# A change to a kernel

A Trainium2 kernel in raw Bass. Each change is traced through the code before it is run; then its result is given, and at the end why.

## The inputs

From the reference program:

~~~python
D_MODEL = 1024
BATCH = 1
SEQ = 256
DEPTH = 2
N_META = 16
GRID_W = 64
GLA_HEADS = 4
GLA_DK = 64
GLA_DV = 128
GLA_KEY = GLA_HEADS * GLA_DK
GLA_VAL = GLA_HEADS * GLA_DV
GLA_RANK = 16
GLA_TAU = 16.0
CHUNK = 64
ATT_HEADS = 8
ATT_KV_HEADS = 2
HEAD_DIM = 64
ATT_Q = ATT_HEADS * HEAD_DIM
ATT_KV = ATT_KV_HEADS * HEAD_DIM
Q_BLOCK = 128
ROPE_THETA = 10000.0
D_FF = 2816
EPS = 1e-6
IN_SIZES = (GLA_KEY, GLA_KEY, GLA_VAL, GLA_VAL, GLA_RANK, GLA_RANK,
            ATT_Q, ATT_KV, ATT_KV, D_MODEL, D_MODEL)
D_IN = sum(IN_SIZES)
SPLIT_POINTS = tuple(int(s) for s in np.cumsum(IN_SIZES)[:-1])
POOL_WINDOWS = (2, 4, 8, 16)
N_POOL_GROUPS = len(POOL_WINDOWS)
POOL_GROUP_DIM = D_MODEL // 8
POOL_DIM = N_POOL_GROUPS * POOL_GROUP_DIM
N_HEADS = D_MODEL // 128
QK_NOPE = 64
QK_ROPE = 32
V_DIM = 64
Q_LORA = 384
KV_LORA = 256
ATTN_DIM = N_HEADS * V_DIM
D_FF_2 = 4 * D_MODEL
N_MOD = 6
IN_SPLITS = (POOL_DIM, Q_LORA, KV_LORA, QK_ROPE, D_MODEL, D_MODEL)
def setup_inputs(seed=0):
    out = dict(first_inputs(seed))
    for name, value in second_inputs(seed + 1).items():
        if name != "x":
            out[name + "_2"] = value
    return out
def setup_inputs(seed=0):
    import zlib
    import numpy as np
    out = dict(_drawn_inputs(seed))
    spreads = {}
    factors = {'gla_b2': 3.128,
     'gla_gn': 6.023,
     'q_norm': 8.0,
     'k_norm': 8.0,
     'b_merge': 8.0,
     'final_norm': 2.754,
     'ln1_g_2': 8.0,
     'ln2_g_2': 4.576,
     'b_ada_2': 2.669,
     'q_norm_g_2': 8.0,
     'kv_norm_g_2': 8.0,
     'pool_scale_2': 8.0,
     'final_g_2': 2.82}
    for name, (base, spread) in spreads.items():
        noise = np.random.default_rng([zlib.crc32(name.encode()), seed]).standard_normal(out[name].shape)
        drawn = base * np.exp(spread * noise) if base else spread * noise
        out[name] = __import__('jax').numpy.asarray(drawn.astype(out[name].dtype))
    for name, factor in factors.items():
        out[name] = (out[name] * factor).astype(out[name].dtype)
    return out
~~~

## The kernel

This version passes the check below. Parts that the changes do not touch are left out, as marked.

~~~python
from collections import namedtuple
from contextlib import ExitStack
import numpy as np
import concourse.bass as bass
from concourse import mybir
F32 = mybir.dt.float32
F32R = mybir.dt.float32r
I32 = mybir.dt.int32
ACT = mybir.ActivationFunctionType
ALU = mybir.AluOpType
AX = mybir.AxisListType.X
P = 128
L = 2
D = 1024
KD = D // P
META = 16
SEQ = 256
T = META + SEQ
N = SEQ
# ... lines 20 to 24 left out
GLA_H, GLA_DK, GLA_DV, CHUNK = 4, 64, 128, 64
TILES = [(0, META), (META, P), (META + P, P)]
CHUNKS = [(0, 0, META)] + [(1 + i // 2, 64 * (i % 2), CHUNK) for i in range(4)]
# ... lines 28 to 56 left out
TA, TB, TN = slice(0, T), slice(META, T), slice(0, N)
# ... lines 58 to 64 left out
def stream(x, kk, cols):
    if isinstance(x, Lying):
        past = x.at + x.turn * (kk % 2)
        return x.tile[:, kk, cols.start + past:cols.stop + past]
    return x[:, kk, cols]
# ... lines 70 to 75 left out
def streams(c, stage):
    hi, lo = {"h": (c.h_hi, c.h_lo), "a": (c.a_hi, c.a_lo), "b": (c.b_hi, c.b_lo), "y": (c.y_hi, c.y_lo)}.get(stage[0], (c.xn_hi, c.xn_lo))
# ... lines 78 to 81 left out
def weight_stream():
    blocks, units, first, at = [], [], {}, 0
    def block(widths):
# ... lines 85 to 91 left out
    def ffn(l, f):
        first["gu", l, f] = len(units)
        for _ in range(2 * FG):
            block([1024, 1024])
        first["dn", l, f] = len(units)
        for _ in range(8):
            block([1408, 1408])
    for l in range(L):
        ffn(l, 0)
        first["mix", l] = len(units)
        for _ in range(MIX1):
            block([1024, 1024])
        ffn(l, 1)
    for l in range(L):
        first["mix2", l] = len(units)
        for widths in M2_UNITS:
            block(widths)
        first["ff1", l] = len(units)
        for _ in range(16):
            block([1024, 1024])
        first["ff2", l] = len(units)
        for _ in range(16):
            block([1024, 1024])
# ... lines 115 to 121 stand in the diff
    "cleared", "pooled", "last_scaled",
]
class Marks:
    def __init__(self, nc, ctx, known):
        self.sem = {n: ctx.enter_context(nc.semaphore(n)) for n in SEMAPHORES}
        self.count = dict.fromkeys(SEMAPHORES, 0)
        self.known, self.value = known, {}
    def up(self, name, key=None, by=1):
        self.count[name] += by
        if key is not None:
            assert (name, key) not in self.value, (name, key)
            self.value[name, key] = self.count[name]
        return self.sem[name], by
    def at(self, name, key):
        return self.sem[name], self.known[name, key] if self.known else 1
    def newest(self, name):
        assert self.count[name] > 0, name
        return self.sem[name], self.count[name]
class Chip:
    def __init__(self, nc, ctx, args):
        self.nc, self.arg = nc, args
        self.bank = [ctx.enter_context(nc.psum_tensor(f"bank{i}", [P, 512], F32)) for i in range(8)]
# ... lines 144 to 157 left out
        self.full, self.gate = sb("full", [P, 2, T]), sb("gate", [P, 2, T])
        self.raw = [sb("raw_a", [P, RAW_W]), sb("raw_b", [P, RAW_W])]
        self.all_hi = sb("w_hi", [P, 4, UNIT_W], F32R, 256, 192)
        self.vb = nc.alloc_sbuf_tensor_at("vb", [P, 3, P], F32, offset=place - 4 * 3 * P)
        self.lt = nc.alloc_sbuf_tensor_at("lt", [P, 3, P], F32, offset=place - 4 * (UNIT_W + 3 * P))
        self.all_lo = sb("w_lo", [P, 4, UNIT_W], F32R, 256, 192)
        self.w_hi, self.w_lo = ([a[:, u, :] for u in range(4)] for a in (self.all_hi, self.all_lo))
# ... lines 165 to 170 left out
        self.v1, self.bada, self.half = sb("v1", [P, V1_ALL]), sb("bada", [P, L, 48]), sb("half", [P, 20])
# ... lines 172 to 176 left out
        self.c_rows, self.ada_raw = sb("c_rows", [P, D]), sb("ada_raw", [P, 2 * D])
# ... lines 178 to 244 left out
    return at if at in (4, 5) else (2, 3, 0, 1)[at - 6] if 5 < at < 10 else at % 4 if at < 22 else (at + 1) % 4
def gate_of(at):
    return at - 10 if at < 12 else at - 14 if at < 22 else at - 15
def f_of(c, n, cols=TN):
    return (c.full, c.gate)[n // 2 % 2][:, n % 2, cols]
def weights_of(c, u):
    w = UNITS[u][2]
    if u in (4, 5):
        return c.early[u - 4]
    return c.w_hi[u % 4][:, 0:w], c.w_lo[u % 4][:, 0:w]
def raw_of(c, u):
# ... lines 256 to 267 stand in the diff
    return (c.full, c.gate, c.sq_pair, c.gate)[i]
def both_ways(c, j):
    return (c.full, c.gate)[j][:, 0, :]
def finish(chains, place):
    for _, end, chain in chains:
        if end == place:
            for _ in chain:
                pass
def step(chains, place):
    for begin, _, chain in chains:
        if place >= begin:
            next(chain, None)
def sync_program(c, k):
    sp, arg = c.nc.sync, c.arg
    ada_after, vectors_after = {}, {}
    for l in range(L):
        for f in range(2):
            b = UNITS[FIRST["gu", l, f]][0]
            ada_after[b + 3 if l or f else b + 4] = (l, f, 0)
            for j in range(1, FG):
                ada_after[b + 2 * j + 5] = (l, f, j)
            ada_after[b + 26] = (l, f, FG)
        if l + 1 < L:
            vectors_after[UNITS[FIRST["dn", l, 1]][0] + 1] = l + 1
    def load(n):
        col, first, count = BLOCKS[n]
        w = sum(UNITS[first + i][2] for i in range(count))
# ... lines 295 to 302 stand in the diff
        elif (l, f) == (0, 0):
            sp.wait_ge(k.sem["w_lo"], BLOCKS[2][1] + BLOCKS[2][2])
        else:
            sp.wait_ge(*k.at("sum_mm", ("ffn", l, f)))
        if j == 0 and (f or l == 0):
            sp.dma_start(c.c_rows[:, :], arg["c_rows"]).then_inc(*k.up("c_in", (l, f), by=16))
        at = (f * 12 + j) * 2 * D
        sp.dma_start(c.ada_raw[:, :], arg["ada_w"][l, :, at:at + 2 * D]).then_inc(*k.up("ada_in", (l, f, j), by=16))
    def load_vectors1(l):
        if l:
            sp.wait_ge(*k.at("x_lo", ("g", "ffn", l - 1, 1, KD - 1)))
            sp.dma_start(c.v1[:, :], arg["vec1"][l]).then_inc(*k.up("vec_in", (1, l), by=16))
# ... lines 315 to 335 stand in the diff
            sp.dma_start(c.cst[:, 0:C_FIRST], arg["const"][:, 0:C_FIRST]).then_inc(*k.up("ones_in", 0, by=16))
        if n == 3:
            load_small()
        if n == 8:
            sp.dma_start(c.cst[:, C_FIRST:], arg["const"][:, C_FIRST:]).then_inc(*k.up("table_in", by=16))
            sp.dma_start(c.msk[:, :, :], arg["masks"].rearrange("p (d t) -> p d t", d=2)).then_inc(*k.up("table_in", by=16))
            sp.dma_start(c.v2[:, :, :], arg["vec2"].rearrange("l p n -> p l n")).then_inc(*k.up("table_in", "all", by=16))
# ... lines 343 to 346 left out
    sp.wait_ge(*k.at("scaled", ("final", 0)))
    sp.dma_start(arg["out"][:, 0:2, :], c.xg[:, 0:2, :]).then_inc(*k.up("out_done", by=16))
    sp.wait_ge(*k.at("last_scaled", "final"))
    sp.dma_start(arg["out"][:, 6:8, :], c.xg[:, 6:8, :]).then_inc(*k.up("out_done", "sp", by=16))
    sp.wait_ge(*k.at("out_done", "sp"))
    sp.wait_ge(*k.at("out_done_act", "act"))
def gpsimd_program(c, k):
# ... lines 354 to 357 left out
    pool.wait_ge(*k.at("fn_v", ("xg", KD - 1)))
# ... lines 359 to 361 left out
def tensor_program(c, k):
    pe, bank, cst = c.nc.tensor, c.bank, c.cst
    free = [[] for _ in range(8)]
    def take(b):
        for name, key in free[b]:
# ... lines 367 to 369 left out
        pe.matmul(o, wh, xh, start=start, stop=False)
        pe.matmul(o, wl, xh, start=False, stop=False)
        return pe.matmul(o, wh, xl, start=False, stop=stop)
    def weights(u):
        pe.wait_ge(k.sem["w_lo"], u + 1)
        return weights_of(c, u)
# ... lines 376 to 378 left out
    def tile(u, b, cols, xh, xl, k_tiles=KD, rows=P):
        take(b)
        wh, wl = weights(u)
        for kk in range(k_tiles):
            s = slice(kk * rows, (kk + 1) * rows)
            m = product(bank[b][0:rows, cols], wh[:, s], wl[:, s], stream(xh, kk, cols), stream(xl, kk, cols), kk == 0, kk == k_tiles - 1)
        end_unit(u, m)
    def first_units(xh, xl, stage):
        for b in range(4):
            take(b)
# ... lines 389 to 405 stand in the diff
        take(b0)
        take(b0 + 1)
        wa, wb = weights(u), weights(u + 1)
        for kk in range(KD):
            pe.wait_ge(*k.at("x_hi", (*stage, kk)))
            s = slice(kk * P, (kk + 1) * P)
            for b, (wh, wl) in enumerate((wa, wb)):
                o = bank[b0 + b][:, cols]
                pe.matmul(o, wh[:, s], stream(xh, kk, cols), start=kk == 0, stop=False)
                pe.matmul(o, wl[:, s], stream(xh, kk, cols), start=False, stop=False)
                if b == 0:
                    pe.wait_ge(*k.at("x_lo", (*stage, kk)))
                m = pe.matmul(o, wh[:, s], stream(xl, kk, cols), start=False, stop=kk == KD - 1)
                if kk == KD - 1:
# ... lines 420 to 440 left out
    def half_tiles(u, bs, cols, xh, xl, ready=()):
# ... lines 442 to 461 left out
    def norm_sum(b, cols, key):
        n = cols.stop - cols.start
        take(b)
        pe.wait_ge(*k.at("sums", (key if key != ("ln1", 0) else "fn", KD - 1)))
        if key == ("ffn", 0, 0):
            pe.wait_ge(*k.at("ones_in", 0))
# ... lines 468 to 471 left out
    def ffn(l, f):
        u, stage, cols = FIRST["gu", l, f], ("ffn", l, f), LIVE[l] if f else TA
        to, (hh, hl) = packed(cols), streams(c, ("h", l, f))
# ... lines 475 to 482 left out
        for g in range(4):
            for half in range(2):
                for j in range(2):
# ... lines 486 to 489 left out
                    if g == 0 and j == 0:
                        pe.wait_ge(*k.at("x_lo", ("h", l, f, FG - 2 + half, 1)))
# ... lines 492 to 498 left out
    def log_gates(l):
        take(4)
        pe.wait_ge(*k.at("x_lo", ("lr", l)))
        xh, xl = streams(c, ("mix", l))
        for kk in range(KD):
# ... lines 504 to 516 left out
    def gla(l):
        pe.wait_ge(*k.at("gla_v", ("la", l, 2)))
        for d in range(2):
            for p in range(2):
# ... lines 521 to 537 left out
                for s, ch in enumerate(ORDER[d][:SUMS[l][d]]):
                    t, po, _ = CHUNKS[ch]
# ... lines 540 to 685 left out
    def mixer(l):
        u0, stage, live = FIRST["mix", l], ("mix", l), LIVE[l]
        leading_units(u0, TA, TA, stage)
        chains = [(3, 6, log_gates(l)), (7, 34, gla(l)), (8, 38, attention(l))]
        for u in range(50):
# ... lines 691 to 709 left out
            elif u < 42:
# ... lines 711 to 714 left out
                xh, xl = streams(c, ("b" if branch_b else "a", l))
# ... lines 716 to 729 left out
    def ff(l):
        u, stage = FIRST["ff1", l], ("ff", l)
# ... lines 732 to 739 left out
        for g in range(4):
            for half in range(2):
                for part in range(2):
                    for j in range(2):
# ... lines 744 to 747 left out
                        if g == 0 and part == 0 and j == 0:
                            pe.wait_ge(*k.at("x_lo", ("f", l, 16 * half + 15)))
# ... lines 750 to 756 left out
    def latent_sum(l, name, squares):
        pe.wait_ge(*k.at("sums", (name, l)))
# ... lines 759 to 847 left out
    def mixer2(l):
        u0, stage = FIRST["mix2", l], ("ln1", l)
# ... lines 850 to 855 left out
        for at in range(47):
# ... lines 857 to 878 left out
            elif at < 39:
# ... lines 880 to 882 left out
                elif at < 35:
# ... lines 884 to 888 left out
            else:
                b = (at - 39) % 4
                if at == 39:
                    tiles_as_ready(u, 0, TN, c.y2_hi, c.y2_lo, ("y2", l))
                elif at > 40:
                    tile(u, b, TN, c.y2_hi, c.y2_lo)
                free[b] = [("tile_v", ("res2", l, at - 39))]
# ... lines 896 to 902 stand in the diff
        if l == 0:
            pe.wait_ge(*k.at("table_in", "all"))
        mixer(l)
        ffn(l, 1)
    for l in range(L):
        mixer2(l)
        ff(l)
    take(7)
    pe.wait_ge(*k.at("sums", ("final", KD - 2)))
    pe.matmul(bank[7][:, TN], c.ones, c.sumsq[:, TB], start=True, stop=False)
    pe.wait_ge(*k.at("square_a", ("final", KD - 1)))
    pe.matmul(bank[7][:, TN], c.ones, c.sq2[:, TN], start=False, stop=True).then_inc(*k.up("sum_mm", "final"))
def scalar_program(c, k):
    nc, bank, cst = c.nc, c.bank, c.cst
    act = nc.scalar
    def load_table(table_set):
        act.add_instruction(mybir.InstLoadActFuncSet(name=nc.get_next_instruction_name(), act_func_set_id=table_set))
    def split_hi(u):
# ... lines 921 to 928 stand in the diff
        assert k.count["w_hi"] == u + 1
    def inverse_root(dst, src, scale, line, key):
        act.activation(dst, src, ACT.Ln, bias=c.eps, scale=scale).then_inc(*k.up(line))
        act.wait_ge(*k.newest(line))
        act.activation(dst, dst, ACT.Exp, scale=-0.5).then_inc(*k.up(line, key))
    def root_of_mean(b, cols, key):
        act.wait_ge(*k.at("sum_mm", key))
        inverse_root(c.rstd[:, cols], bank[b][:, 0:cols.stop - cols.start], 1.0 / D, "rstd", key)
    def square(m, cols, key):
        if m > 2:
            act.wait_ge(*k.at("sums", (key, m - 2)))
        dst = (c.sq, c.sq2)[m % 2][:, 0:cols.stop - cols.start] if m else c.sumsq[:, cols]
        act.activation(dst, c.x[:, m, cols], ACT.Square).then_inc(*k.up("square_a", (key, m)))
    def before_norm(stage, kk, gain, cols, to):
        hi = stream(streams(c, stage)[0], kk, to)
        act.activation(hi, c.x[:, kk, cols], ACT.Copy, scale=gain[:, kk:kk + 1]).then_inc(*k.up("x_hi", ("g", *stage, kk)))
    def normalised(stage, cols, to, held):
# ... lines 946 to 948 left out
        for kk in range(KD):
            f, hi = c.full[:, kk % 2, 0:to.stop - to.start], stream(streams(c, stage)[0], kk, to)
# ... lines 951 to 953 left out
            else:
                act.wait_ge(k.sem["unit_done"], held)
            act.activation(hi, f, ACT.Copy).then_inc(*k.up("x_hi", (*stage, kk)))
            if kk == 4:
                split_hi(held + 2)
    def norm_scale(stage, held):
# ... lines 960 to 963 left out
        else:
            root_of_mean(7, LIVE[stage[1]] if stage[0] == "ffn" and stage[2] else TA if stage[0] == "ffn" else TB, stage)
    def two_norms(stage):
        act.wait_ge(*k.at("sum_mm", stage))
        inverse_root(c.rstd2[:, :], bank[7][:, 0:N], 1.0 / D, "rstd", "fn")
        act.wait_ge(*k.at("fn_v", "sum"))
        inverse_root(c.rstd[:, TB], c.sumsq2[:, :], 1.0 / D, "rstd", stage)
    def shift_column(l, first):
        act.wait_ge(*k.at("mod_v", ("gain", l)))
        hi = streams(c, ("ff" if first else "ln1", l))[0]
        for i, part in enumerate((1.0, 0.5)):
# ... lines 975 to 997 stand in the diff
    def ffn(l, f, after):
        u, stage, cols = FIRST["gu", l, f], ("ffn", l, f), LIVE[l] if f else TA
        to = packed(cols)
        norm_scale(stage, u + 2)
        load_table(SILU_SET)
        for i in range(FG):
            for b in range(4):
# ... lines 1005 to 1010 left out
                else:
                    act.wait_ge(*k.at("gated", (l, f, i, j)))
                    act.activation(stream(streams(c, ("h", l, f))[0], 2 * i + j, to), c.full[:, j, to], ACT.Copy).then_inc(*k.up("x_hi", ("h", l, f, i, j)))
                u += 1
            if i == 0 and (f or l == 0):
                act.wait_ge(*k.at("c_in", (l, f)))
                act.activation(c.c_rows[:, :], c.c_rows[:, :], ACT.Silu).then_inc(*k.up("c_act", (l, f)))
        for g in range(4):
            if g == 3:
                if f == 0:
                    act.wait_ge(*k.at("low_rank_in", l))
                    act.activation(c.lr_hi[:, :], c.lr_raw[:, :], ACT.Copy).then_inc(*k.up("x_hi", ("lr", l)))
                    act.activation(c.w2s[:, :], c.w2c[:, :], ACT.Copy).then_inc(*k.up("x_hi", ("w2", l)))
# ... lines 1024 to 1028 left out
            for s in range(4):
                if not (g == 3 and s == 3):
                    split_hi(u + 4)
                if s >= 2:
# ... lines 1033 to 1037 left out
                    elif l + 1 < L:
                        if m == 0:
                            act.wait_ge(*k.at("vec_in", (1, l + 1)))
                        before_norm(("ffn", l + 1, 0), m, c.v1[:, V_GAIN:V_GAIN + 8], cols, cols)
                    else:
# ... lines 1043 to 1045 left out
                        if m > 2:
                            act.wait_ge(*k.at("sums", ("fn", m - 2)))
                        act.activation(c.gate[:, m % 2, 0:N] if m else c.sumsq2[:, :], c.x[:, m, TB], ACT.Square,
                                       scale=c.vg[:, G_FN + m:G_FN + m + 1]).then_inc(*k.up("square_a", ("fn", m)))
                u += 1
    def log_gates(l):
        act.wait_ge(*k.at("gla_mm", ("lr", l)))
        for s in (0, 64):
            act.activation(c.lrT[s:s + 32, :], bank[4][0:32, 0:T], ACT.Copy).then_inc(*k.up("gla_a", ("lrT", l) if s else ("lr_hi", l)))
# ... lines 1055 to 1067 left out
    def gla(l):
        for i in range(4):
# ... lines 1070 to 1079 left out
            act.activation(c.kend_t[:, i % 2, :, :].rearrange("p t n -> p (t n)"), bank[4][:, 0:3 * P], ACT.Copy).then_inc(
# ... lines 1081 to 1084 left out
        def square(h, to=c.sq):
            act.activation(to[:, live], bank[2 + h % 2][:, live], ACT.Square).then_inc(*k.up("gla_a", ("square", l, h)))
        for p in range(2):
# ... lines 1088 to 1101 left out
            for h in (2 * p, 2 * p + 1):
# ... lines 1103 to 1109 left out
                act.activation(stream(streams(c, ("a", l))[0], h, packed(live)), c.full[:, 0, live], ACT.Copy).then_inc(*k.up("x_hi", ("a", l, h)))
                yield
    def attention(l):
        b_s, b_t, b_o = 5, 6, 7
        live = LIVE[l]
        for j in range(6):
# ... lines 1116 to 1121 left out
            if j < 5:
# ... lines 1123 to 1125 left out
                act.activation(c.sq2[:, live if j < 4 else TA], c.qb[:, j, live] if j < 4 else c.kb[:, :], ACT.Square).then_inc(*k.up("att_a", ("square", l, j)))
# ... lines 1127 to 1137 left out
        def turned(step, j, b, dst):
            act.wait_ge(*k.at("att_mm", ("turned", l, step, j)))
            act.activation(dst, bank[b][:, 0:3 * P].rearrange("p (t n) -> p t n", t=3), ACT.Copy).then_inc(
                *k.up("att_a", ("turned", l, step, j)))
        def output(p):
            act.wait_ge(*k.at("att_mm", ("o", l, p)))
            act.activation(stream(streams(c, ("b", l))[0], p, packed(live)), bank[b_o][:, live], ACT.Copy).then_inc(*k.up("x_hi", ("b", l, p)))
# ... lines 1145 to 1161 left out
    def moved(u, dst, b, key, bias=None, scale=1.0, rows=slice(0, P), cols=TA):
# ... lines 1163 to 1178 left out
        u0, stage, live = FIRST["mix", l], ("mix", l), LIVE[l]
# ... lines 1180 to 1183 left out
        for at in range(50):
# ... lines 1185 to 1256 left out
        for kk in range(n_k):
# ... lines 1258 to 1292 left out
        u0, stage = FIRST["mix2", l], ("ln1", l)
# ... lines 1294 to 1298 left out
        for at in range(47):
# ... lines 1300 to 1370 left out
    def ff(l, after):
        u, stage = FIRST["ff1", l], ("ff", l)
        norm_scale(stage, u + 2)
        def high(n):
            act.wait_ge(*k.at("tile_v", ("f", l, n)))
            act.activation(c.f_hi[:, n, :], f_of(c, n), ACT.Copy).then_inc(*k.up("x_hi", ("f", l, n)))
        for n in range(32):
            split_hi(u + 4)
            act.wait_ge(*k.at("tile_v", ("ff1", l, n)))
            act.activation(f_of(c, n), f_of(c, n), ACT.Relu, bias=f_of(c, n, slice(N, N + 1))).then_inc(*k.up("tile_a", ("relu", l, n)))
# ... lines 1381 to 1408 left out
    for kk in (2, 4):
        act.wait_ge(*k.at("scaled", ("final", kk)))
        act.dma_start(c.arg["out"][:, kk:kk + 2, :], c.xg[:, kk:kk + 2, :]).then_inc(*k.up("out_done_act", "act" if kk == 4 else None, by=16))
def vector_program(c, k):
    dve, bank, cst = c.nc.vector, c.bank, c.cst
    def split_lo(u):
        if u >= len(UNITS) or u < k.count["w_lo"]:
            return
        hi, lo = weights_of(c, u)
        dve.wait_ge(k.sem["w_hi"], u + 1)
        dve.tensor_tensor(lo, raw_of(c, u), hi.bitcast(F32), ALU.subtract).then_inc(*k.up("w_lo"))
        assert k.count["w_lo"] == u + 1
    def low(dst, src, hi, key):
        dve.wait_ge(*k.at("x_hi", key))
        dve.tensor_tensor(dst, src, hi.bitcast(F32), ALU.subtract).then_inc(*k.up("x_lo", key))
    def rope_angles():
# ... lines 1425 to 1435 left out
        dve.tensor_scalar(turns, angle, 1.0 / two_pi, magic, ALU.mult, ALU.add).then_inc(*k.up("rope_v"))
        dve.wait_ge(*k.newest("rope_v"))
        dve.tensor_scalar(turns, turns, -magic, None, ALU.add).then_inc(*k.up("rope_v"))
        for part in (c1, c2, c3):
            dve.wait_ge(*k.newest("rope_v"))
            dve.scalar_tensor_tensor(out=angle, in0=turns, scalar=-part, in1=angle, op0=ALU.mult, op1=ALU.add).then_inc(*k.up("rope_v"))
        dve.wait_ge(*k.newest("rope_v"))
        dve.tensor_scalar(rest, angle, np.pi / 2, None, ALU.add).then_inc(*k.up("rope_v"))
# ... lines 1444 to 1446 left out
        dve.scalar_tensor_tensor(out=rest, in0=turns, scalar=-two_pi, in1=rest, op0=ALU.mult, op1=ALU.add).then_inc(*k.up("rope_v"))
# ... lines 1448 to 1460 left out
        for kk in range(KD):
# ... lines 1462 to 1468 left out
    def before_norm(stage, kk, gain, cols, to):
        hi, lo = (stream(x, kk, to) for x in streams(c, stage))
        dve.wait_ge(*k.at("x_hi", ("g", *stage, kk)))
        dve.scalar_tensor_tensor(out=lo, in0=c.x[:, kk, cols], scalar=gain[:, kk:kk + 1], in1=hi.bitcast(F32),
                                 op0=ALU.mult, op1=ALU.subtract).then_inc(*k.up("x_lo", ("g", *stage, kk)))
# ... lines 1474 to 1481 left out
    def scaled_tile(u, dst, b, key, rows=P):
        dve.wait_ge(k.sem["unit_done"], u + 1)
# ... lines 1484 to 1493 left out
    def shift_column(l, first):
        hi, lo = streams(c, ("ff" if first else "ln1", l))
        for i, part in enumerate((1.0, 0.5)):
            dve.wait_ge(*k.at("x_hi", ("shift", l, first, i)))
            dve.scalar_tensor_tensor(out=lo.tile[:, :, lo.at + N + i], in0=c.mod_all[:, l, first:first + 8], scalar=part, in1=hi.tile[:, :, hi.at + N + i].bitcast(F32),
                                     op0=ALU.mult, op1=ALU.subtract).then_inc(*k.up("x_lo", ("shift", l, first, i)))
    def gains(l):
        dve.wait_ge(*k.at("ada_v", (l, 1, FG)))
        for i, (g, sc) in enumerate(((V_LN1, 8), (V_LN2, 32))):
            o = c.gain[:, l, i, :]
            dve.scalar_tensor_tensor(out=o, in0=c.mod_all[:, l, sc:sc + 8], scalar=1.0, in1=c.v2[:, l, g:g + 8], op0=ALU.add,
# ... lines 1505 to 1509 left out
    def in_place(cols, gain, rstd, key, tiles=range(KD)):
        for kk in tiles:
            dve.scalar_tensor_tensor(out=c.x[:, kk, cols], in0=c.x[:, kk, cols], scalar=gain[:, kk:kk + 1], in1=rstd,
                                     op0=ALU.mult, op1=ALU.mult).then_inc(*k.up("scaled", (key, kk)))
    def add_squares(m, cols, key):
        if m == 0:
            return
        total = c.sumsq[:, cols]
        dve.wait_ge(*k.at("square_a", (key, m)))
# ... lines 1519 to 1531 stand in the diff
        if j == 0:
            dve.wait_ge(*k.at("c_act", (l, f) if f or l == 0 else (l - 1, 1)))
        dve.wait_ge(*k.at("ada_in", (l, f, j)))
        for i in range(2):
            w, n = c.ada_raw[:, i * D:(i + 1) * D], 24 * f + 2 * j + i
            dve.tensor_tensor_reduce(out=w, in0=w, in1=c.c_rows[:, :], scale=1.0, scalar=c.bada[:, l, n:n + 1], op0=ALU.mult, op1=ALU.add,
                                     accum_out=c.mod_all[:, l, n:n + 1]).then_inc(*k.up("ada_v", (l, f, j) if i else None))
    def ffn(l, f, after):
        u, stage, cols = FIRST["gu", l, f], ("ffn", l, f), LIVE[l] if f else TA
        to = packed(cols)
        norm_scale(stage, u + 2)
        for i in range(FG):
            for b in range(4):
                j, key = b - 2, (l, f, i, b - 2)
                if b < 2:
                    dve.wait_ge(k.sem["unit_done"], u + 1)
# ... lines 1548 to 1551 left out
                else:
                    dve.wait_ge(*k.at("gate_a", key))
                    dve.wait_ge(k.sem["unit_done"], u + 1)
                    if i:
                        dve.wait_ge(*k.at("x_lo", ("h", l, f, i - 1, j)))
                    dve.tensor_tensor(c.full[:, j, to], c.gate[:, j, to], bank[b][:, to], ALU.mult).then_inc(*k.up("gated", key))
                split_lo(u + 4)
                if b >= 2:
                    hi, lo = (stream(x, 2 * i + j, to) for x in streams(c, ("h", l, f)))
                    low(lo, c.full[:, j, to], hi, ("h", l, f, i, j))
                u += 1
            if (l, f, i) == (0, 0, 0):
                dve.wait_ge(*k.at("first_in", "all"))
                dve.wait_ge(*k.at("bada_in", 0))
# ... lines 1566 to 1571 left out
        for g in range(4):
# ... lines 1573 to 1576 left out
            for s in range(4):
                if s >= 2:
                    m, b = 2 * g + s - 2, 4 + s - 2
                    dve.wait_ge(k.sem["unit_done"], u + 1)
# ... lines 1581 to 1588 left out
                    dve.tensor_tensor(c.x[:, m, cols], c.x[:, m, cols], part, ALU.add).then_inc(*k.up("tile_v", ("dn", l, f, m)))
# ... lines 1590 to 1593 left out
                if s >= 2:
# ... lines 1595 to 1599 left out
                    else:
                        if m == 0:
                            shift_column(0, 0)
                        if m:
                            dve.wait_ge(*k.at("square_a", ("fn", m)))
                            dve.tensor_tensor(c.sumsq2[:, :], c.sumsq2[:, :], c.gate[:, m % 2, 0:N], ALU.add).then_inc(
# ... lines 1606 to 1608 left out
    def log_gates(l):
        dve.memset(c.la[:, 0, :], 0.0).then_inc(*k.up("gla_v", ("clear", l)))
        dve.wait_ge(*k.at("gla_a", ("lrT", l)))
        dve.tensor_tensor(c.lrT[32:64, :], bank[4][0:32, 0:T], c.lrT[0:32, :].bitcast(F32), ALU.subtract).then_inc(*k.up("gla_v", ("lr_lo", l)))
        yield
        for t, (c0, n) in enumerate(TILES):
            la = c.la[0:n, t, :]
            dve.wait_ge(*k.at("gla_a", ("ln", l, t)))
            dve.scalar_tensor_tensor(out=la, in0=bank[1 + t][0:n, :], scalar=0.0, in1=la, op0=ALU.min, op1=ALU.subtract).then_inc(
# ... lines 1618 to 1620 left out
    def gla(l):
        dve.wait_ge(*k.at("tile_a", ("qk", l, 3)))
        for d in range(2):
            for p in range(2):
# ... lines 1625 to 1627 left out
                last = (META - 1, META + CHUNK - 1) if d == 0 else (0, META)
                dve.tensor_copy(c.decay[:, i, 0:1], c.e_cum[:, 0, last[0]:last[0] + 1]).then_inc(*k.up("gla_v"))
                dve.tensor_copy(c.decay[:, i, 1:5], c.e_cum[:, 0, last[1]:T:CHUNK]).then_inc(*k.up("gla_v"))
# ... lines 1631 to 1641 left out
                for s in range(1, n_sums):
                    dve.wait_ge(*k.newest("gla_v"))
                    dve.scalar_tensor_tensor(out=c.states[:, i, s, :], in0=c.states[:, i, s - 1, :],
                                             scalar=c.decay[:, i, order[s]:order[s] + 1],
                                             in1=bank[3 if CHUNKS[order[s]][1] else 2][:, s * P:(s + 1) * P],
                                             op0=ALU.mult, op1=ALU.add).then_inc(*k.up("gla_v", ("state", l, i) if s == n_sums - 1 else None))
                yield
        live = LIVE[l]
        for p in range(2):
# ... lines 1651 to 1660 left out
            for j in range(2):
                dve.tensor_tensor(both_ways(c, j)[:, live], c.att[2 * j][:, live], c.att[2 * j + 1][:, live], ALU.add).then_inc(
# ... lines 1663 to 1665 left out
            if live == TB:
# ... lines 1667 to 1669 left out
                for h in (2 * p, 2 * p + 1):
                    dve.tensor_tensor(c.full[:, h % 2, live], bank[2 + h % 2][:, live], c.gate[:, h % 2, live], ALU.mult).then_inc(
# ... lines 1672 to 1681 left out
            for h in (2 * p, 2 * p + 1):
# ... lines 1683 to 1692 left out
                hi, lo = (stream(x, h, packed(live)) for x in streams(c, ("a", l)))
                low(lo, f, hi, ("a", l, h))
                yield
    def attention(l):
# ... lines 1697 to 1743 left out
        for step in range(8):
            softmax(step, (0, 1), (b_s, b_t))
            if step and step % 2 == 0:
                p = step // 2 - 1
                hi, lo = (stream(x, p, packed(live)) for x in streams(c, ("b", l)))
# ... lines 1749 to 1751 left out
        hi, lo = (stream(x, 3, packed(live)) for x in streams(c, ("b", l)))
        low(lo, bank[b_o][:, live], hi, ("b", l, 3))
        yield
    def mixer(l):
        u0, stage, live = FIRST["mix", l], ("mix", l), LIVE[l]
# ... lines 1757 to 1764 left out
        for at in range(50):
# ... lines 1766 to 1802 left out
            if l == L - 1 and at in (21, 25):
                for h in ((at - 21) // 2, (at - 21) // 2 + 1):
                    dve.wait_ge(*k.at("gla_v", ("gated", l, h)))
                    hi, lo = (stream(x, h, TN) for x in streams(c, ("a", l)))
# ... lines 1807 to 1810 left out
            if 38 <= at < 42:
                for m in (2 * at - 76, 2 * at - 75):
                    dve.wait_ge(*k.at("x_hi", ("y", l, m)))
                    hi, lo = (stream(x, m, packed(live)) for x in streams(c, ("y", l)))
# ... lines 1815 to 1817 left out
        for kk, part in enumerate(squares, 1):
# ... lines 1819 to 1821 left out
            dve.tensor_tensor(total, total, part, ALU.add).then_inc(*k.up("sums", (name, l) if kk == n_k - 1 else None))
# ... lines 1823 to 1826 left out
        for kk in range(n_k):
# ... lines 1828 to 1830 left out
        for kk in range(n_k):
# ... lines 1832 to 1851 left out
        for _ in range(3):
# ... lines 1853 to 1861 left out
    def pooled(l):
        for b in (c.u_pool, c.s_pool):
            dve.memset(b[:, :, 0:META], 0.0).then_inc(*k.up("pooled"))
        for at in range(7):
# ... lines 1866 to 1868 left out
            if at in (0, 1, 2, 4):
# ... lines 1870 to 1873 left out
                while s < w:
                    dst = c.s_pool[:, i, :]
                    dve.wait_ge(*k.newest("pooled"))
                    dve.tensor_tensor(dst[:, META:T], cur[:, META:T], cur[:, META - s:T - s], ALU.add).then_inc(*k.up("pooled"))
# ... lines 1878 to 1881 left out
                dve.scalar_tensor_tensor(out=c.p_full[:, g, 16:N], in0=cur[:, META + 16:T], scalar=1.0 / w, in1=own[:, 16:N], op0=ALU.mult,
                                         op1=ALU.subtract).then_inc(*k.up("pooled"))
                dve.wait_ge(*k.newest("pooled"))
                dve.tensor_tensor(few, few, own[:, 0:16], ALU.subtract).then_inc(*k.up("pooled", (l, g)))
# ... lines 1886 to 1913 left out
    def mixer2(l):
        u0, stage = FIRST["mix2", l], ("ln1", l)
# ... lines 1916 to 1920 left out
        for at in range(47):
# ... lines 1922 to 1938 left out
            elif 31 <= at < 39:
                dve.wait_ge(*k.at("tile_a", ("gate", l, 15)))
                dve.wait_ge(k.sem["unit_done"], u + 1)
                for j, b in zip((2 * at - 62, 2 * at - 61), bs):
                    g = c.gates2[:, j, :]
                    dve.scalar_tensor_tensor(out=g, in0=g, scalar=1.0, in1=bank[b][:, 0:N], op0=ALU.add, op1=ALU.mult).then_inc(
                        *k.up("tile_v", ("merge2", l, at, b)))
                if at >= 35:
                    dve.wait_ge(*k.newest("tile_v"))
                    for m in (2 * at - 70, 2 * at - 69):
                        g = c.gates2[:, m, :]
                        dve.tensor_tensor(g, g, c.gates2[:, 8 + m, :], ALU.add).then_inc(*k.up("tile_v", ("merged2", l, m)))
            elif at >= 39:
                m = at - 39
                dve.wait_ge(k.sem["unit_done"], u + 1)
                dve.scalar_tensor_tensor(out=c.x[:, m, TB], in0=bank[m % 4][:, 0:N], scalar=c.mod_all[:, l, 16 + m:17 + m], in1=c.x[:, m, TB],
                                         op0=ALU.mult, op1=ALU.add).then_inc(*k.up("tile_v", ("res2", l, m)))
# ... lines 1956 to 1966 left out
            if 35 <= at < 39:
                for m in (2 * at - 70, 2 * at - 69):
                    dve.wait_ge(*k.at("x_hi", ("y2", l, m)))
                    dve.scalar_tensor_tensor(out=c.y2_lo[:, m, :], in0=c.gates2[:, m, :], scalar=0.5, in1=c.y2_hi[:, m, :].bitcast(F32),
                                             op0=ALU.mult, op1=ALU.subtract).then_inc(*k.up("x_lo", ("y2", l, m)))
            u += 1
    def ff(l, after):
        u, stage = FIRST["ff1", l], ("ff", l)
# ... lines 1975 to 1992 left out
        for s in range(32):
            if s % 8 >= 6:
                j = s % 2
                m = 2 * (s // 8) + j
                dve.wait_ge(k.sem["unit_done"], u + 1)
                dve.scalar_tensor_tensor(out=c.x[:, m, TB], in0=bank[4 + j][:, 0:N], scalar=c.mod_all[:, l, 40 + m:41 + m], in1=c.x[:, m, TB],
                                         op0=ALU.mult, op1=ALU.add).then_inc(*k.up("tile_v", ("x2", l, m)))
# ... lines 2000 to 2003 left out
            if s % 8 >= 6:
                if after == "final":
                    if m < KD - 1:
# ... lines 2007 to 2010 left out
                    add_squares(m, TB, after)
                if l + 1 < L:
                    if m == 0:
                        shift_column(l + 1, 0)
                    before_norm(("ln1", l + 1), m, c.gain[:, l + 1, 0, :], TB, TN)
            u += 1
# ... lines 2017 to 2027 stand in the diff
    for l in range(L):
        ffn(l, 0, ("mix", l))
        if l == 0:
            dve.wait_ge(*k.at("cleared", "att"))
            dve.wait_ge(*k.at("table_in", "all"))
        mixer(l)
        ffn(l, 1, ("ffn", l + 1, 0) if l + 1 < L else ("ln1", 0))
# ... lines 2035 to 2039 left out
    for kk in (0, 2, 4):
# ... lines 2041 to 2075 left out
def _constants():
# ... lines 2077 to 2085 left out
    row, col = np.repeat(np.arange(SEQ // 64), 64).astype(f32), np.tile(np.arange(64), SEQ // 64).astype(f32)
# ... lines 2087 to 2090 left out
    which = (d // 32) * 16 + d % 16
# ... lines 2092 to 2110 left out
def _layout(inp):
# ... lines 2112 to 2114 left out
    f["x0"] = h.T.reshape(KD, P, T).transpose(1, 0, 2).reshape(P, KD * T)
# ... lines 2116 to 2119 left out
    w2[:, 96:98, :] = i["gla_b2"].reshape(L, 1, 512)
    f["w2cat"] = w2
    f["lr_w"] = np.stack([_units(i["w_in"][l][:, 1536:1568], 32) for l in range(L)])
    f["vec1"] = np.stack([np.concatenate([
        _columns(i["norm_gains"][l].reshape(-1)), _columns(i["b_merge"][l].reshape(-1)), _columns(i["gla_gn"][l]),
        np.concatenate([i["q_norm"][l]] * 2)[:, None], np.concatenate([i["k_norm"][l]] * 2)[:, None]], axis=1) for l in range(L)])
    f["vecg"] = np.concatenate([_columns(i["final_norm"]), _columns(i["final_g_2"])], axis=1)
    f["ada_w"] = i["w_ada_2"].reshape(L, D, ADA_N // P, P).transpose(0, 3, 2, 1).reshape(L, P, ADA_N // P * D)
    f["c_rows"] = np.broadcast_to(i["c_2"][0], (P, D))
# ... lines 2129 to 2134 stand in the diff
def _layer2(i):
    ws, vs = [], []
    for l in range(L):
        w = i["w_in_2"][l]
        swap = np.roll(np.arange(ROPE), ROPE // 2)
        uq = i["w_uq_2"][l].reshape(QL, MH, QK)
        uq = np.concatenate([uq, uq[:, :, NOPE + swap]], axis=2).reshape(QL, MH * P)
        kr = np.concatenate([w[:, 1152:1184], w[:, 1152 + swap]], axis=1)
        uk = i["w_uk_2"][l].reshape(KVL, 512)
        uv = i["w_uv_2"][l].reshape(KVL, 512)
# ... lines 2145 to 2161 left out
    for _ in range(2):
# ... lines 2163 to 2173 left out
~~~

## The check

Each version is built for the chip and then run in the instruction-level simulator with its race detector on. The run must end, and the outputs must be finite and agree with the reference within bounds. A version can fail by a data race, a semaphore race, a deadlock, NaN or inf, wrong values, a read of memory that it has not written, or a refusal by the build. The simulator fills memory that was never written with NaN and refuses most reads of bytes that still belong to an earlier tile.

## Change 1, to the kernel above

~~~diff
--- before.py
+++ after.py
@@ -115,7 +115,7 @@
     return blocks, units, first
 BLOCKS, UNITS, FIRST = weight_stream()
 SEMAPHORES = [
-    "raw_even", "raw_odd", "piece_in_0", "piece_in_1", "piece_in_2", "piece_in_3", "piece_in_4", "piece_in_5", "piece_in_6", "piece_in_7", "third_in", "x_in_0", "x_in_1", "x_in_2", "x_in_3", "ones_in", "first_in", "table_in", "bada_in", "vec_in", "low_rank_in", "ada_in", "c_in", "out_done", "out_done_act",
+    "raw_even", "raw_odd", "piece_in_0", "piece_in_1", "piece_in_2", "piece_in_3", "piece_in_4", "piece_in_5", "piece_in_6", "piece_in_7", "third_in", "x_in_0", "x_in_1", "x_in_2", "x_in_3", "x_in_4", "ones_in", "first_in", "table_in", "bada_in", "vec_in", "low_rank_in", "ada_in", "c_in", "out_done", "out_done_act",
     "unit_done", "lead_mm", "sum_mm", "gla_mm", "att_mm",
     "w_hi", "piece_hi", "x_hi", "tile_a", "square_a", "rstd", "gla_a", "att_a", "rope_a", "gate_a", "c_act",
     "w_lo", "piece_lo", "x_lo", "scaled", "tile_v", "sums", "gla_v", "att_v", "ada_v", "rope_v", "mod_v", "fn_v", "gated",
@@ -256,12 +256,13 @@
     block, at, w = UNITS[u]
     return (c.ada_raw if block == 2 else c.raw[block % 2])[:, at:at + w]
 PIECES = 8
-def piece_columns(q):
-    return slice(q // 2 * 2 * P, q // 2 * 2 * P + 2 * P)
+X_LOADS = [slice(0, 1), slice(1, 2), slice(2, 4), slice(4, 6), slice(6, 8)]
 def raw_piece(c, q):
-    return c.raw[q % 2][:, 0:2048].rearrange("p (u n) -> p u n", u=2)[:, :, piece_columns(q)]
+    return c.raw[q % 2][:, q // 2 * 4 * P:(q // 2 + 1) * 4 * P]
+def raw_by_unit(c, q):
+    return raw_piece(c, q).rearrange("p (u n) -> p u n", u=4)
 def piece_of(half_units, q):
-    return half_units[:, 2 * (q % 2):2 * (q % 2) + 2, piece_columns(q)]
+    return half_units[:, :, q * P:(q + 1) * P]
 def piece_split(k, name, q):
     return k.at("piece_" + name, q) if q < PIECES - 2 else (k.sem["w_" + name], 2 * (q - PIECES + 2) + 2)
 def square_pair(c, i):
@@ -295,8 +296,12 @@
         if n > 2:
             old = BLOCKS[n - 2 if n != 4 else 0]
             sp.wait_ge(k.sem["w_lo"], old[1] + old[2])
-        sp.dma_start((c.ada_raw if n == 2 else c.raw[n % 2])[:, 0:w], arg["weights"][:, col:col + w]).then_inc(
-            *k.up("third_in" if n == 2 else ("raw_even", "raw_odd")[n % 2], n, by=16))
+        if n == 2:
+            for i in range(2):
+                half = slice(col + i * D, col + i * D + D)
+                sp.dma_start(c.ada_raw[:, i * D:i * D + D], arg["weights"][:, half]).then_inc(*k.up("third_in", i, by=16))
+            return
+        sp.dma_start(c.raw[n % 2][:, 0:w], arg["weights"][:, col:col + w]).then_inc(*k.up(("raw_even", "raw_odd")[n % 2], n, by=16))
     def load_ada(l, f, j):
         if j:
             sp.wait_ge(*k.at("ada_v", (l, f, j - 1)))
@@ -315,21 +320,23 @@
         sp.dma_start(c.lr_raw[:, :], arg["lr_w"][l]).then_inc(*k.up("low_rank_in", by=16))
         sp.dma_start(c.w2c[:, :], arg["w2cat"][l]).then_inc(*k.up("low_rank_in", l, by=16))
     def load_x(i):
-        sp.dma_start(c.x[:, 2 * i:2 * i + 2, :], x0[:, 2 * i:2 * i + 2, :]).then_inc(*k.up(f"x_in_{i}", 0, by=16))
+        sp.dma_start(c.x[:, X_LOADS[i], :], x0[:, X_LOADS[i], :]).then_inc(*k.up(f"x_in_{i}", 0, by=16))
     def load_piece(q):
-        w = arg["weights"][:, 2048 * (q % 2):2048 * (q % 2) + 2048].rearrange("p (u n) -> p u n", u=2)[:, :, piece_columns(q)]
-        sp.dma_start(raw_piece(c, q), w).then_inc(*k.up(f"piece_in_{q}", 0, by=16))
+        sp.dma_start(raw_piece(c, q), arg["weights"][:, 4 * P * q:4 * P * (q + 1)]).then_inc(*k.up(f"piece_in_{q}", 0, by=16))
     def load_small():
         load_vectors1(0)
         sp.dma_start(c.vg[:, :], arg["vecg"]).then_inc(*k.up("first_in", by=16))
         sp.dma_start(c.posi[RP, :], arg["pos"]).then_inc(*k.up("first_in", "all", by=16))
         sp.dma_start(c.bada[:, :, :], arg["b_ada"].rearrange("l p n -> p l n")).then_inc(*k.up("bada_in", 0, by=16))
     x0 = arg["x0"].rearrange("p (k t) -> p k t", k=KD)
+    load_x(0)
     sp.dma_start(c.v1[:, :], arg["vec1"][0]).then_inc(*k.up("vec_in", (1, 0), by=16))
-    for i in range(4):
+    load_x(1)
+    load_piece(1)
+    for i in range(2, 5):
         load_x(i)
-        load_piece(2 * i)
-        load_piece(2 * i + 1)
+        load_piece(2 * i - 2)
+        load_piece(2 * i - 1)
     for n in range(2, len(BLOCKS)):
         load(n)
         if n == 2:
@@ -389,17 +396,15 @@
         for kk in range(KD):
             s, last = slice(kk * P, (kk + 1) * P), kk == KD - 1
             pe.wait_ge(*k.at("x_hi", (*stage, kk)))
+            pe.wait_ge(*piece_split(k, "hi", kk))
             for u in range(4):
-                if kk % 2 == 0 and u % 2 == 0:
-                    pe.wait_ge(*piece_split(k, "hi", kk + u // 2))
                 pe.matmul(bank[u][:, TA], weights_of(c, u)[0][:, s], stream(xh, kk, TA), start=kk == 0, stop=False)
-            for u in range(4):
-                if kk % 2 == 0 and u % 2 == 0:
-                    pe.wait_ge(*piece_split(k, "lo", kk + u // 2))
-                pe.matmul(bank[u][:, TA], weights_of(c, u)[1][:, s], stream(xh, kk, TA), start=False, stop=False)
             pe.wait_ge(*k.at("x_lo", (*stage, kk)))
             for u in range(4):
-                m = pe.matmul(bank[u][:, TA], weights_of(c, u)[0][:, s], stream(xl, kk, TA), start=False, stop=last)
+                pe.matmul(bank[u][:, TA], weights_of(c, u)[0][:, s], stream(xl, kk, TA), start=False, stop=False)
+            pe.wait_ge(*piece_split(k, "lo", kk))
+            for u in range(4):
+                m = pe.matmul(bank[u][:, TA], weights_of(c, u)[1][:, s], stream(xh, kk, TA), start=False, stop=last)
                 if last:
                     end_unit(u, m)
     def tiles_as_ready(u, b0, cols, xh, xl, stage, lead=None):
@@ -896,7 +901,7 @@
             u += 1
             step(chains, at)
     pe.wait_ge(*k.at("cleared", "first"))
-    for _ in range(5):
+    for _ in range(4):
         pe.matmul(bank[7][:, TA], c.att[0][:, 0:P], c.att[0][:, :], start=True, stop=True)
     for l in range(L):
         ffn(l, 0)
@@ -921,8 +926,10 @@
         if u >= len(UNITS) or u < k.count["w_hi"]:
             return
         block = UNITS[u][0]
-        if UNITS[u][1] == 0:
-            act.wait_ge(*(k.at("third_in", 2) if block == 2 else (k.sem[("raw_even", "raw_odd")[block % 2]], 16 * ((block - 1) // 2))))
+        if block == 2:
+            act.wait_ge(*k.at("third_in", u - 4))
+        elif UNITS[u][1] == 0:
+            act.wait_ge(k.sem[("raw_even", "raw_odd")[block % 2]], 16 * ((block - 1) // 2))
         if u > 5:
             act.wait_ge(k.sem["unit_done"], u - 3)
         act.activation(weights_of(c, u)[0], raw_of(c, u), ACT.Copy).then_inc(*k.up("w_hi"))
@@ -975,23 +982,25 @@
             act.activation(hi.tile[:, :, hi.at + N + i], c.mod_all[:, l, first:first + 8], ACT.Copy, scale=part).then_inc(*k.up("x_hi", ("shift", l, first, i)))
     def split_piece(q):
         act.wait_ge(*k.at(f"piece_in_{q}", 0))
-        act.activation(piece_of(c.all_hi, q), raw_piece(c, q), ACT.Copy).then_inc(*(k.up("piece_hi", q) if q < PIECES - 2 else k.up("w_hi", by=2)))
+        act.activation(piece_of(c.all_hi, q), raw_by_unit(c, q), ACT.Copy).then_inc(*(k.up("piece_hi", q) if q < PIECES - 2 else k.up("w_hi", by=2)))
     def from_input():
         gain = c.v1[:, V_GAIN:V_GAIN + 8]
         stage = ("ffn", 0, 0)
+        def square_two(i):
+            act.activation(square_pair(c, i)[:, :, :], c.x[:, 2 * i:2 * i + 2, :], ACT.Square).then_inc(*k.up("square_a", (stage, i)))
+        act.dma_start(raw_piece(c, 0), c.arg["weights"][:, 0:4 * P]).then_inc(*k.up("piece_in_0", 0, by=16))
         load_table(LN_EXP_SET)
         act.wait_ge(*k.at("vec_in", (1, 0)))
         for kk in range(KD):
-            if kk % 2 == 0:
-                act.wait_ge(*k.at(f"x_in_{kk // 2}", 0))
+            if kk < 2 or kk % 2 == 0:
+                act.wait_ge(*k.at(f"x_in_{kk if kk < 2 else kk // 2 + 1}", 0))
             before_norm(stage, kk, gain, TA, TA)
-            if kk % 2 == 0:
-                split_piece(kk)
-                split_piece(kk + 1)
-        for i in range(4):
-            if i == 3:
-                act.wait_ge(*k.at("sums", (stage, 0)))
-            act.activation(square_pair(c, i)[:, :, :], c.x[:, 2 * i:2 * i + 2, :], ACT.Square).then_inc(*k.up("square_a", (stage, i)))
+            split_piece(kk)
+            if kk in (3, 5):
+                square_two(kk // 2 - 1)
+        square_two(2)
+        act.wait_ge(*k.at("sums", (stage, 0)))
+        square_two(3)
         split_hi(4)
         split_hi(5)
         act.wait_ge(*k.at("ones_in", 0))
@@ -1519,13 +1528,15 @@
         if m > 1:
             dve.wait_ge(*k.newest("sums"))
         dve.tensor_tensor(total, total, (c.sq, c.sq2)[m % 2][:, 0:cols.stop - cols.start], ALU.add).then_inc(*k.up("sums", (key, m)))
+    def add_two_squares(key, i):
+        total = c.full[:, :, :]
+        dve.wait_ge(*k.at("square_a", (key, i)))
+        if i > 1:
+            dve.wait_ge(*k.at("sums", (key, i - 2)))
+        dve.tensor_tensor(total, total, square_pair(c, i)[:, :, :], ALU.add).then_inc(*k.up("sums", (key, i - 1)))
     def add_input_squares(key):
-        total = c.full[:, :, :]
-        for i in range(1, 4):
-            dve.wait_ge(*k.at("square_a", (key, i)))
-            if i > 1:
-                dve.wait_ge(*k.newest("sums"))
-            dve.tensor_tensor(total, total, square_pair(c, i)[:, :, :], ALU.add).then_inc(*k.up("sums", (key, i - 1)))
+        add_two_squares(key, 2)
+        add_two_squares(key, 3)
         dve.wait_ge(*k.newest("sums"))
         dve.tensor_tensor(c.sumsq[:, :], c.full[:, 0, :], c.full[:, 1, :], ALU.add).then_inc(*k.up("sums", (key, KD - 1)))
     def ada_piece(l, f, j):
@@ -2017,11 +2028,11 @@
     dve.wait_ge(*k.at("vec_in", (1, 0)))
     for kk in range(KD):
         before_norm(("ffn", 0, 0), kk, c.v1[:, V_GAIN:V_GAIN + 8], TA, TA)
-        if kk % 2 == 0:
-            for q in (kk, kk + 1):
-                dve.wait_ge(*piece_split(k, "hi", q))
-                dve.tensor_tensor(piece_of(c.all_lo, q), raw_piece(c, q), piece_of(c.all_hi, q).bitcast(F32), ALU.subtract).then_inc(
-                    *(k.up("piece_lo", q) if q < PIECES - 2 else k.up("w_lo", by=2)))
+        dve.wait_ge(*piece_split(k, "hi", kk))
+        dve.tensor_tensor(piece_of(c.all_lo, kk), raw_by_unit(c, kk), piece_of(c.all_hi, kk).bitcast(F32), ALU.subtract).then_inc(
+            *(k.up("piece_lo", kk) if kk < PIECES - 2 else k.up("w_lo", by=2)))
+        if kk == 6:
+            add_two_squares(("ffn", 0, 0), 1)
     add_input_squares(("ffn", 0, 0))
     split_lo(4)
     split_lo(5)
@@ -2129,6 +2140,7 @@
     f["b_ada"] = np.stack([_columns(i["b_ada_2"][l]) for l in range(L)])
     w2, f["vec2"] = _layer2(i)
     f["weights"] = np.concatenate([_layer1_weights(i, l) for l in range(L)] + w2, axis=1)
+    f["weights"][:, 0:4 * D] = f["weights"][:, 0:4 * D].reshape(P, 4, KD, P).transpose(0, 2, 1, 3).reshape(P, 4 * D)
     f["pos"] = np.broadcast_to(i["positions_2"], (32, SEQ))
     f["const"], f["masks"] = _constants()
     return {k: np.ascontiguousarray(v) for k, v in f.items()}
~~~

### Trace

1. The diff in order:
- SEMAPHORES gains `x_in_4`.
- Pieces: `piece_columns` is gone. `raw_piece` is a flat 512-column strip of `raw[q % 2]`, `raw_by_unit` views it as four units, and `piece_of` takes 128 columns of all four units of `w_hi` / `w_lo`. `X_LOADS` has five slices.
- `load(2)` becomes two DMAs into the halves of `ada_raw`, both on `third_in`, keys 0 and 1.
- SP load order changes: x in five loads, pieces 1 to 7.
- PE `first_units`: one hi wait and one lo wait per kk, products reordered over banks 0 to 3. Warm-up matmuls on bank 7 drop from 5 to 4.
- ACT `split_hi`: block 2 waits per unit on `third_in`.
- ACT `from_input`: issues the piece 0 DMA, and interleaves splits and squares.
- DVE: `add_two_squares`; one piece low split per kk.
- Host: the first 4096 weight columns are permuted.

2. Do the piece layout and the host layout agree? The host turns (u, kk, n) into (kk, u, n), so piece q is columns 512q to 512q+511 with four units of 128. `load_piece(q)` reads exactly `4 * P * q:4 * P * (q + 1)`. In SBUF, q=0 goes to raw[0] at 0:512, q=3 to raw[1] at 512:1024, and q=7 to raw[1] at 1536:2048. No strips overlap. `piece_of` gives [128, 4, 128] at columns q*128, and PE at kk reads `s = slice(kk * P, (kk + 1) * P)` of each unit, the same bytes. The right-hand side is reshaped after a transpose, which makes a copy, so the in-place assignment is sound. Later blocks begin at column 4096 and are untouched.

3. Is each piece loaded once? Piece 0 comes from ACT and piece 1 from SP after x 1. Then i=2 gives 2 and 3, i=3 gives 4 and 5, and i=4 gives 6 and 7. Each has its own `piece_in_{q}`, at 16. ACT issues its own DMA before it waits on it, so no cycle starts there.

4. Are x tiles waited for? At kk=0 ACT waits for `x_in_0` (0:1), at kk=1 `x_in_1` (1:2), at kk=2 `x_in_2` (2:4), at kk=4 `x_in_3` (4:6), at kk=6 `x_in_4` (6:8). These match `X_LOADS`. DVE reads x only behind the `x_hi` of that kk.

5. Do the piece counts agree with `piece_split`? For q below 6 the key is in `piece_hi` / `piece_lo`. Piece 6 raises `w_hi` to 2 and piece 7 to 4, and `2 * (q - PIECES + 2) + 2` gives 2 and 4. The low side is the same. Is `raw` reused too soon? `load(3)` writes raw[1] after `w_lo` reaches 4, when piece 7 is done. `load(4)` needs `w_lo` at 2 for raw[0], when piece 6 and all even pieces are done, and SP has passed the wait for 4 anyway. That closes with `sp.wait_ge(k.sem["w_lo"], old[1] + old[2])`.

6. PE groups. At kk=0 the four hi-by-hi products carry start, each in its own bank 0 to 3. Then the hi-by-lo-x products follow after the `x_lo` wait, and lo-by-hi after `piece_split(k, "lo", kk)`. At kk=7 the final product has `stop=last` and `end_unit`. All three products are present for each kk. One warm-up fewer leaves bank 7 without any stale group, since each had start and stop.

7. Squares. At kk=3 `square_two(0)` fills `full` from x 0:2. At kk=5 `square_two(1)` fills `gate` from x 2:4. After the loop pair 2 goes to `sq_pair`; then ACT waits for `sums` (stage, 0) and overwrites `gate` with pair 3. Who raises that count? DVE at kk=6, through `add_two_squares(..., 1)`, behind `square_a` 1. DVE needs ACT only up to piece 6 before that, and ACT reaches piece 7 and pair 2 without DVE. No cycle. Additions 2 and 3 wait for sums keys 0 and 1, and the last sum waits for the newest. The read-after-write on `full` is therefore guarded each time, as same-engine reads on VectorE require.

8. Block 2. SP runs
`for i in range(2): ... sp.dma_start(c.ada_raw[:, i * D:i * D + D], ...).then_inc(*k.up("third_in", i, by=16))`.
Nothing stands between the trips. Key 0 has value 16 and key 1 has value 32. ACT runs `act.wait_ge(*k.at("third_in", u - 4))`: for u=4 it waits for 16, for u=5 for 32. Block 2 is units 4 and 5, 1024 columns each, so the halves themselves match `raw_of`.

9. Does 16 mean that half 0 has landed? The Trainium skill's page on DMA bandwidth and descriptors says that each DMA's 16 comes as single increments from engines that finish independently, and that with two DMAs in flight on one semaphore a wait for the first multiple can be met partly by increments of the second. Both halves can be in flight together. For instance, 15 increments from half 0 and one from half 1 make 16, while some partitions of half 0 are still unwritten. Being on the same SP queue does not help, since completion is not FIFO.

10. Could something order them otherwise? `load(2)` has no wait (`if n > 2` skips it). The second DMA's issue does not depend on ACT: `split_hi(4)` comes after `square_two(3)` and nothing makes SP hold half 1 for it. So the wait for 16 is open to different increments on every schedule, whatever the actual timing. The u=5 wait for 32 covers the total and is sound.

11. Do other shared counters show the same shape? `first_in` and `table_in` are waited for at "all", and `low_rank_in` after its second DMA. `raw_even` / `raw_odd` reloads are held by `w_lo`, which follows from the preceding load having been consumed. Pieces and x loads each have a semaphore of their own. Only `third_in` is waited on midway with both DMAs outstanding.

12. Does `load_ada(0, 0, 0)` overwrite `ada_raw` early? It waits for `w_lo` at 6, after units 4 and 5, so no.

13. Weighing: layout, loops, squares and matmul groups hold. The one fault is the wait for `third_in` at 16, which either half's increments can meet. An actual stale read of unit 4 would follow from the same fault, but the ambiguous wait is there on all schedules and is met first. The forecast is a semaphore race at ACT's `split_hi(4)`.

Verdict before the run: it fails with a semaphore race (chance of passing: 6 in 100).

### Result

The version failed with a semaphore race.

~~~text
SemaphoreRace: Activation (I-17397) waits for semaphore $110 third_in >= 16, which can be met by SP (I-161) (incremented it to 16) and also by SP (I-162) (incremented it to 32): on hardware the wait may pass after either.
~~~

## Trying a fix

Steps 8 to 10 found it: Activation I-17397 is `split_hi(4)`, and SP's I-161 and I-162 are the two halves raising `third_in` to 16 and 32. Unit 4 needs a count that only half 0 raises, so each half gets its own semaphore; both loads stay in flight.

~~~diff
--- before.py
+++ after.py
@@ -116,5 +116,5 @@
 BLOCKS, UNITS, FIRST = weight_stream()
 SEMAPHORES = [
-    "raw_even", "raw_odd", "piece_in_0", "piece_in_1", "piece_in_2", "piece_in_3", "piece_in_4", "piece_in_5", "piece_in_6", "piece_in_7", "third_in", "x_in_0", "x_in_1", "x_in_2", "x_in_3", "x_in_4", "ones_in", "first_in", "table_in", "bada_in", "vec_in", "low_rank_in", "ada_in", "c_in", "out_done", "out_done_act",
+    "raw_even", "raw_odd", "piece_in_0", "piece_in_1", "piece_in_2", "piece_in_3", "piece_in_4", "piece_in_5", "piece_in_6", "piece_in_7", "third_in_0", "third_in_1", "x_in_0", "x_in_1", "x_in_2", "x_in_3", "x_in_4", "ones_in", "first_in", "table_in", "bada_in", "vec_in", "low_rank_in", "ada_in", "c_in", "out_done", "out_done_act",
     "unit_done", "lead_mm", "sum_mm", "gla_mm", "att_mm",
     "w_hi", "piece_hi", "x_hi", "tile_a", "square_a", "rstd", "gla_a", "att_a", "rope_a", "gate_a", "c_act",
@@ -300,5 +300,5 @@
             for i in range(2):
                 half = slice(col + i * D, col + i * D + D)
-                sp.dma_start(c.ada_raw[:, i * D:i * D + D], arg["weights"][:, half]).then_inc(*k.up("third_in", i, by=16))
+                sp.dma_start(c.ada_raw[:, i * D:i * D + D], arg["weights"][:, half]).then_inc(*k.up(f"third_in_{i}", 0, by=16))
             return
         sp.dma_start(c.raw[n % 2][:, 0:w], arg["weights"][:, col:col + w]).then_inc(*k.up(("raw_even", "raw_odd")[n % 2], n, by=16))
@@ -928,5 +928,5 @@
         block = UNITS[u][0]
         if block == 2:
-            act.wait_ge(*k.at("third_in", u - 4))
+            act.wait_ge(*k.at(f"third_in_{u - 4}", 0))
         elif UNITS[u][1] == 0:
             act.wait_ge(k.sem[("raw_even", "raw_odd")[block % 2]], 16 * ((block - 1) // 2))
~~~

Each of `third_in_0` and `third_in_1` now has one DMA that raises it to 16, so the waits for units 4 and 5 each have one possible source. The kernel holds one semaphore more, and a left-out line could still name `third_in`. The printed waits on the other shared load counters ask for totals or follow reloads held back by consumption. A hidden fault in the reordered start remains possible, but the printed lines show none. Chance of passing: 89 in 100.

The patched version passed the check.

The passing check confirms the patch: each half of `ada_raw` has its own semaphore, and the waits for units 4 and 5 each have a single DMA behind them. This cures the fault without adding order. Both loads may still be in flight together, and nothing of the change is given up beyond one more semaphore. The patched version was not run on a chip.

## Why change 1 failed

The rule is in the Trainium skill's page on DMA bandwidth and descriptors: a DMA's 16 is a sum of increments from engines that finish independently, so two DMAs in flight on one semaphore can make up the first 16 between them. In the starting kernel one DMA filled block 2, and 16 was the whole count.

On a chip, ACT's split of unit 4 could read partitions not yet written.

The trace in hindsight. The forecast was right. Step 10 decided it: `load(2)` has no wait between its halves, so the second DMA is ordered neither after ACT's wait for unit 4 nor after the increments of the first. Steps 8 and 9 give the counts. The patched version keeps the piece layout, the x loads, the squares and the reordered products, and it passed the check in the simulator. It also leaves the other shared counters of step 11 unchanged.

To carry over. When one DMA is split into several that share a semaphore, check each wait for a value below the total: unless the later DMA is issued only after that wait has passed, or after the earlier DMA's full count has arrived, give each part in flight its own semaphore or wait for the total.
